# A change to a kernel

A Trainium2 kernel in raw Bass. Each change is traced through the code before it is run; then its result is given, and at the end why.

## The inputs

From the reference program:

~~~python
D_MODEL = 1024
BATCH = 1
SEQ = 1024
DEPTH = 1
DEC_BATCH = 8
DEC_SEQ = 4
PAST_LEN = 8192
PAGE_SIZE = 128
N_META = 16
CHUNK = 64
EPS = 1e-6
SSM_EXPAND = 2
D_INNER = SSM_EXPAND * D_MODEL
SSM_HEAD_DIM = 64
SSM_HEADS = D_INNER // SSM_HEAD_DIM
SSM_GROUPS = 4
SSM_STATE = 128
SSM_CONV = 4
SSM_XBC = D_INNER + 2 * SSM_GROUPS * SSM_STATE
GDN_HEADS = 8
GDN_DK = 128
GDN_DV = 128
GDN_CONV = 4
GDN_QKV = GDN_HEADS * (2 * GDN_DK + GDN_DV)
D_FF = 2816
FFN_CONV = 3
IN_SIZES = (D_INNER, SSM_XBC, SSM_HEADS, GDN_QKV, GDN_HEADS, GDN_HEADS, GDN_HEADS * GDN_DV, D_MODEL, D_MODEL)
IN_DIM = sum(IN_SIZES)
kernel_name = "hybrid_ssd_gdn_convffn_meta_step"
~~~

The reference program's inputs, by name, type and shape:

~~~text
x_prompt: float32 [1, 1024, 1024]
x_sample: float32 [8, 4, 1024]
state_ssm: float32 [1, 8, 32, 64, 128]
state_ssm_conv: float32 [1, 8, 3, 3072]
state_gdn: float32 [1, 8, 8, 128, 128]
state_gdn_conv: float32 [1, 8, 3, 3072]
state_ffn_conv: float32 [1, 8, 2, 2816]
meta_tokens: float32 [16, 1024]
norm_mix_w: float32 [1, 1024]
w_in: float32 [1, 1024, 11312]
ssm_conv_w: float32 [1, 4, 3072]
ssm_conv_b: float32 [1, 3072]
ssm_dt_bias: float32 [1, 32]
ssm_a_log: float32 [1, 32]
ssm_d: float32 [1, 32]
ssm_norm_w: float32 [1, 2048]
gdn_conv_w: float32 [1, 4, 3072]
gdn_dt_bias: float32 [1, 8]
gdn_a_log: float32 [1, 8]
gdn_norm_w: float32 [1, 128]
w_ssm_out: float32 [1, 2048, 1024]
w_gdn_out: float32 [1, 1024, 1024]
w_o: float32 [1, 1024, 1024]
norm_ffn_w: float32 [1, 1024]
w_up: float32 [1, 1024, 5632]
ffn_conv_w: float32 [1, 3, 2816]
ffn_conv_b: float32 [1, 2816]
w_down: float32 [1, 2816, 1024]
norm_f_w: float32 [1024]
~~~

## The kernel

This version passes the check below. Parts that the changes do not touch are left out, as marked.

~~~python
from contextlib import ExitStack, contextmanager
import numpy as np
import concourse.bass as bass
from concourse import mybir
ALU = mybir.AluOpType
ACT = mybir.ActivationFunctionType
AX = mybir.AxisListType.X
F32 = mybir.dt.float32
F32R = mybir.dt.float32r
BF16 = mybir.dt.bfloat16
P = 128
DM = 1024
KD = DM // P
META, SEQ, NB, NT = 16, 1024, 8, 4
TP = META + SEQ
TS = NB * NT
T = TP + TS
C = 104
# ... lines 19 to 21 left out
HG = 8
H = HS + HG
DI = HS * PS
XT, GT = 24, 24
ZT, OT = 16, 8
NTILE = XT + GT + ZT + OT + 16
NSCAN = XT + GT + ZT + OT
W4 = 4
FF, FT, W3 = 2816, 22, 3
EPS = 1e-6
# ... lines 32 to 41 left out
        self.sem, self.per = nc.alloc_semaphore(name), per
    def at(self, rnd, k=None):
        return self.per * rnd + (self.per if k is None else k) + 1
    def ahead(self, rnd):
        return self.per * rnd + 1
class Loads:
    def __init__(self, nc, name, places, dmas=1, primed=0):
        self.sems = [nc.alloc_semaphore(f"{name}{i}") for i in range(places)]
        self.dmas, self.primed = dmas, primed
    def prime(self, eng):
        for s in self.sems:
            eng.sem_inc(s, self.primed)
    def at(self, rnd):
        return 16 * self.dmas * (rnd + 1) + self.primed
    def ahead(self, rnd):
        return 16 * self.dmas * rnd + self.primed
def prime(eng, *events):
    for e in events:
        eng.sem_inc(e.sem, 1)
# ... lines 61 to 72 left out
def norm_phase(nc, tag, x, w_in, ones, hi=None, lo=None, out=None, x_in=None, con=None, masks=None):
    with phase(nc) as ctx:
        sb = allocator(ctx, nc)
        CN = NCOL[0][1]
        sq, v = sb(f"{tag}_sq", [P, 2, KD, CN]), sb(f"{tag}_v", [P, 2, KD, CN])
        w, eps, lnv, rstd = (sb(f"{tag}_{n}", s) for n, s in (("w", [P, KD]), ("eps", [P, 1]), ("ln", [P, 3, CN]),
# ... lines 79 to 85 left out
        eps_set, squared, folded, summed, ln_done, rstd_done, scaled, hi_done, lo_done = (
# ... lines 87 to 114 left out
        def _(act):
# ... lines 116 to 125 left out
            act.wait_ge(eps_set.sem, eps_set.at(0))
            for n, (c0, cn) in enumerate(NCOL):
# ... lines 128 to 130 left out
                act.activation(lnv[:, n, 0:cn], ps[:, n, 0:cn], ACT.Ln, bias=eps[:, 0:1], scale=1.0 / DM).then_inc(ln_done.sem, 1)
# ... lines 132 to 139 left out
        def _(dve):
            prime(dve, eps_set, folded, scaled, lo_done)
            dve.memset(eps[:, :], EPS).then_inc(eps_set.sem, 1)
# ... lines 143 to 191 left out
def gates_phase(nc, d, hi, lo, tab, con, sums):
    NCH = NC + 1
    with phase(nc) as ctx:
# ... lines 195 to 254 left out
        def _(act):
# ... lines 256 to 270 left out
            act.activation(tab["E"][0:C, :, :], acc[0:C, :, :], ACT.Exp).then_inc(ev["decays_done"].sem, 1)
# ... lines 272 to 282 left out
        def _(dve):
# ... lines 284 to 289 left out
            dve.memset(raw[:, :, :], 0.0).then_inc(ev["zeroed"].sem, 1)
# ... lines 291 to 293 left out
            dve.wait_ge(ev["zeroed"].sem, ev["zeroed"].at(0, 1))
# ... lines 295 to 339 left out
            dve.scalar_tensor_tensor(out=tab["nBE"][0:C, :, :], in0=tab["beta"][0:C, :, :], scalar=-1.0,
                                     in1=tab["E"][0:C, :, HS:H], op0=ALU.mult, op1=ALU.mult).then_inc(ev["be_done"].sem, 1)
# ... lines 342 to 345 left out
def project_phase(nc, d, hi, lo, scratch, sums, first, sel):
    CT = XT + GT
    UW, UP = 3 + TP + 7 * NB, TP + 7 * NB
    with phase(nc) as ctx:
# ... lines 350 to 359 left out
        consts_in = Loads(nc, "p_consts_in", 1, 3)
# ... lines 361 to 381 left out
        def _(sp):
# ... lines 383 to 385 left out
            sp.dma_start(cw[:, :, :], d["conv_w"]).then_inc(consts_in.sems[0], 16)
            sp.dma_start(cb[:, :], d["conv_b"]).then_inc(consts_in.sems[0], 16)
            sp.dma_start(old[:, :, :], d["conv_old"]).then_inc(consts_in.sems[0], 16)
            def store(m, u, i, kind):
# ... lines 390 to 394 left out
                sp.dma_start(scratch[bass.ds(m, 1)].rearrange("a p n -> p a n"), O[:, u:u + 1, :]).then_inc(stored.sems[u], 16)
            def body(m, u, i, kind):
                if not isinstance(m, int):
                    sp.wait_ge(lo_done[u].sem, lo_done[u].at(i))
                    sp.dma_start(w[:, u:u + 1, :, :],
                                         d["w_in"][bass.ds(m + 2, 1)].rearrange("a p k n -> p a k n")).then_inc(w_in.sems[u], 16)
                store(m, u, i, kind)
            def load_first(kind):
                if kind == "sigmoid":
                    for u in range(2):
                        sp.wait_ge(stored.sems[u], stored.at(NSCAN // 2 - 1))
                    sp.dma_start(sel[3 * H:3 * H + 3, :, :], sums[:, 0:C].rearrange("(a h) n -> a h n", a=3)).then_inc(
                        first_in.sems[0], 16)
                    sp.dma_start(first[:, :, :], scratch[0:NSCAN, :, 0:C].rearrange("m p n -> p m n")).then_inc(
# ... lines 409 to 474 left out
        def _(dve):
# ... lines 476 to 480 left out
            dve.wait_ge(consts_in.sems[0], consts_in.at(0))
# ... lines 482 to 486 left out
            def body(m, u, i, kind):
# ... lines 488 to 494 left out
                dve.tensor_scalar(Y[:, u, 0, 0:UP], U[:, u, 0:UP], cw[:, bass.ds(m, 1), 0:1],
                                            cb[:, bass.ds(m, 1)], ALU.mult, ALU.add).then_inc(tap[u].sem, 1)
# ... lines 497 to 504 left out
        def _(pool):
            prime(pool, *old_put, *new_got)
            pool.wait_ge(consts_in.sems[0], consts_in.at(0))
            with pool.Fori(0, CT // 2) as i:
                for u in range(2):
                    pool.wait_ge(tap[u].sem, tap[u].ahead(i))
                    pool.tensor_copy(
                        seqs(U[:, u, :])[:, :, 0:3],
                        old[:, bass.ds(2 * i + u, 1), :].rearrange("p a (b t) -> p (a b) t", t=3)).then_inc(old_put[u].sem, 1)
                    pool.wait_ge(evacuated[u].sem, evacuated[u].at(i))
                    pool.tensor_copy(new[:, bass.ds(2 * i + u, 1), 0:3], U[:, u:u + 1, TP:TP + 3]).then_inc(new_got[u].sem, 1)
                    pool.tensor_copy(
                        new[:, bass.ds(2 * i + u, 1), 3:27].rearrange("p a (b t) -> p (a b) t", t=3),
                        seqs(U[:, u, :])[:, :, 4:7]).then_inc(new_got[u].sem, 1)
EARLY = (XT - G) * 4 * TS + (NSCAN - XT + G) * TS
def early_views(early):
    flat = early[:, :, :].rearrange("p m n -> p (m n)")
    n = (XT - G) * 4 * TS
    return (flat[:, 0:n].rearrange("p (m a i) -> p m a i", a=4, i=TS),
            flat[:, n:EARLY].rearrange("p (m i) -> p m i", i=TS))
def scan_phase(nc, d, tab, con, scratch, mixed, sums, chunk0):
# ... lines 526 to 530 left out
    XG, ZG = HPG * PS, NHB * P
    tag = "scan"
    with phase(nc) as ctx:
# ... lines 534 to 536 left out
        sel = [con["selT"], buf("sel", [P, H, C], BF16)]
        cd = [chunk0, buf("chunk1", [P, NSCAN, c])]
# ... lines 539 to 543 left out
        CW = P
        D, X, TL = buf("D", [P, 2, 2, HG // 2, CW]), buf("X", [P, HG // 2, CW]), buf("TL", [P, HG // 2, CW])
        mat = buf("mat", [P, 2, HG // 2, c])
        ss, rs, lg, be = buf("ss", [P, 3, HG]), buf("rs", [P, 2, 2, HG]), buf("lg", [P, 3, HG]), buf("os", [P, 5, HG])
        ors, eps = buf("ors", [P, HG]), buf("eps", [P, 1])
# ... lines 549 to 554 left out
        S = buf("S", [P, 1, HG, P])
# ... lines 556 to 559 left out
        def both(which, pair, l, m=c):
            w = 1 << l
            n = CW if w > 16 else c // (2 * w) * 2 * w
            t = D[0:m, which, 0, pair, 0:CW]
            step = HG // 2 * CW
            return bass.AP(tensor=t.tensor, offset=t.offset, ap=[list(t.ap[0]), [2 * w, n // (2 * w)], [step + w, 2], [1, w]])
        def both_half(which, hb):
            t = D[0:c, which, 0, 2 * hb, 0:CW]
# ... lines 568 to 576 left out
            return c - (1 << l) if 2 << l > c else c // 2
        A, B, E_ = (0, 1), (2, 3), (4, 5, 6, 7)
        PAIR = B + A
        def upper(hb):
            return dec[0:c, hb, :, :].rearrange("p (x y) i -> p x y i", y=2)[:, 0::2, :, :]
        def halves(ap):
            return ap.rearrange("p (x y) i -> p x y i", y=2)
# ... lines 584 to 597 stand in the diff
        m_segL, a_decL, a_id, a_R = E("m_segL"), E("a_decL"), E("a_id"), E("a_R", 4 * (nl - 1))
        v_C, v_D1, v_D2 = E("v_C", 2), E("v_D1", 2), E("v_D2", 2)
        m_KS, m_VN, m_QS, m_AV, m_SU, m_oT = (E("m_KS", 2), E("m_VN", 2), E("m_QS", 2), E("m_AV", 2),
                                              E("m_SU", 2), E("m_oT", 2))
        m_x, m_B, m_CB, m_sseg, m_in, m_inter, m_h, m_z, m_yT = (
            E("m_x", 4), E("m_B"), E("m_CB"), E("m_sseg", 8), E("m_in", 4), E("m_inter", 4), E("m_h", 4),
            E("m_z", 4), E("m_yT", 4))
        a_qsq, a_k, a_ksq, a_ln, a_rs, a_kT, a_kbT, a_dec = (
            E("a_qsq"), E("a_k", 2), E("a_ksq"), E("a_ln"), E("a_rs"), E("a_kT", 2), E("a_kbT", 2), E("a_dec", 2))
        a_X, a_vn, a_osq, a_oln, a_ors, a_on = (E("a_X", 4 * nl), E("a_vn", 2), E("a_osq"), E("a_oln"), E("a_ors"),
                                              E("a_on"))
        a_B, a_cb, a_sdec, a_ysq, a_yln, a_yrs, a_x, a_yn = (E("a_B"), E("a_cb"), E("a_sdec", 8), E("a_ysq", 4), E("a_yln"),
                                                        E("a_yrs"), E("a_x", 4), E("a_yn", 4))
        v_vb, v_ss, v_kn, v_kbn, v_AT, v_qk, v_T, v_TTn = (
            E("v_vb", 2), E("v_ss", 2), E("v_kn"), E("v_kbn"), E("v_AT", 2), E("v_qk", 2),
            E("v_T", 4 * nl), E("v_TTn", 4 * nl))
        v_res, v_o1, v_o2, v_S0, v_S1, v_oq, v_oss, v_yg = (
            E("v_res", HG), E("v_o1", 2), E("v_o2", 2), E("v_S0"), E("v_S1", 2), E("v_oq"), E("v_oss"),
            E("v_yg", 2))
        v_xdt, v_wg, v_y1, v_tmp, v_y2, v_h0, v_h1, v_yz, v_ys = (
            E("v_xdt", 4), E("v_wg", 8), E("v_y1", 4), E("v_tmp", 4), E("v_y2", 4), E("v_h0", 4),
            E("v_h1", 4), E("v_yz", 4), E("v_ys", 4))
        v_rq, v_oqs = E("v_rq"), E("v_oqs")
        p_y0 = E("p_y0", 4)
        p_kw, p_mat, p_wx = E("p_kw"), E("p_mat", 2 * levels), E("p_wx", 4)
# ... lines 623 to 630 left out
        def at(tile, t, n=c):
            return tab[tile][0:n, bass.ds(t, 1), :].rearrange("p a m -> p (a m)")
        def decay(t, lo_, hi_):
            return tab["EL"][:, bass.ds(t, 1), lo_:hi_]
        @block.sync
        def _(sp):
            sp.dma_start(drow[:, :], d["ssm_d"].to_broadcast([P, HS])).then_inc(consts_in.sems[0], 16)
            sp.dma_start(snw[:, :], d["ssm_norm"]).then_inc(consts_in.sems[0], 16)
            sp.dma_start(gnw[:, :], d["gdn_norm"]).then_inc(consts_in.sems[0], 16)
# ... lines 640 to 647 stand in the diff
                sp.dma_start(mixed[:, :, bass.ds(t * C, C)].rearrange("m p n -> p m n"),
# ... lines 649 to 660 stand in the diff
            sp.dma_start(sel[0][3 * H:3 * H + 3, :, 0:TS], sums[:, TP:T].rearrange("(a h) n -> a h n", a=3)).then_inc(
                next_in.sems[0], 16)
            sp.dma_start(rest, scratch[XT - G:NSCAN, :, TP:T].rearrange("m p n -> p m n")).then_inc(next_in.sems[0], 16)
            for a in range(4):
                sp.dma_start(rep[:, :, a, :], scratch[0:XT - G, :, TP:T].rearrange("m p n -> p m n")).then_inc(next_in.sems[0], 16)
            sp.wait_ge(v_S1.sem, v_S1.at(NC - 1))
            sp.wait_ge(v_h1.sem, v_h1.at(NC - 1))
            sp.dma_start(d["gdn_new"][0], S[:, 0, :, :].rearrange("p h v -> p (h v)")).then_inc(state_out.sems[0], 16)
# ... lines 669 to 676 left out
        def _(pe):
            prime(pe, m_sseg, m_inter, m_in, m_h, m_z, m_k, m_x, m_v, m_B, m_CB, m_qss, m_seg, m_segL, m_kT, m_kbT, m_G,
                  m_QK, m_T, m_X, m_dTT, m_KS, m_VN, m_QS, m_AV, m_SU, m_yT, m_oT)
            ident = con["ident"]
            def turn(place, bk, tile):
                for k in range(4):
                    ins = pe.transpose(ps[0:c, bk, k * P:(k + 1) * P], cd[place][:, tile + k, :], ident[:, :])
                return ins
            def k_in(u, r):
                pe.wait_ge(loaded.sems[u], 8 * (r - u) + 16)
# ... lines 687 to 696 left out
            def body(t, u, r, first, last):
                ch = cd[u]
                def decays(bk, heads, hidden):
                    out = ps[0:c, bk, 0:4 * c]
                    pe.matmul(out, tab["naccT"][0:3 * H + 3, bass.ds(t * C, c)], heads, start=True, stop=False)
                    return pe.matmul(out, con["identb"][0:c, 0:c], hidden[0:c, 0:4 * c], start=False, stop=True)
                def of(head):
                    return sel[u][0:3 * H + 3, head:head + 4, 0:c]
                def ssd_decays(g, half):
                    n = 2 * g + half
                    if n >= 2:
                        pe.wait_ge(v_wg.sem, v_wg.at(r, n - 1))
# ... lines 709 to 712 left out
                def ssd_inter(g):
                    if g:
                        pe.wait_ge(v_yz.sem, v_yz.at(r, g))
                        pe.wait_ge(v_h1.sem, v_h1.ahead(r))
                    else:
                        pe.wait_ge(v_xdt.sem, v_xdt.at(r))
                        pe.wait_ge(a_x.sem, a_x.at(r))
                        pe.wait_ge(v_h1.sem, v_h1.ahead(r))
# ... lines 721 to 723 left out
                def ssd_inside(g):
                    if g:
                        pe.wait_ge(v_h1.sem, v_h1.at(r, g))
                    else:
                        pe.wait_ge(v_xdt.sem, v_xdt.at(r))
                    for half in range(2):
                        pe.wait_ge(v_wg.sem, v_wg.at(r, 2 * g + half + 1))
                        for k in range(4):
                            ins = pe.matmul(ps[0:c, E_[2], (4 * half + k) * PS:(4 * half + k + 1) * PS],
                                            wg[0:c, half, k, :], xdt[0:c, g * HPG + 4 * half + k, :],
                                            start=True, stop=True)
# ... lines 735 to 740 stand in the diff
                    pe.wait_ge(a_B.sem, a_B.at(r))
                    pe.wait_ge(v_y1.sem, v_y1.at(r, g + 1))
                    lhs = btok[0:c, g, :]
                    pe.matmul(ps[:, E_[2], :], lhs, wx[0:c, g * HPG:(g + 1) * HPG, :].rearrange(
                        "p h v -> p (h v)"), start=True, stop=True).then_inc(m_h.sem, 1)
                def turn_in(bk, tile):
                    return turn(u, bk, tile)
# ... lines 748 to 753 left out
                pe.wait_ge(loaded.sems[u], 8 * (r - u) + 16)
# ... lines 755 to 761 left out
                for g in range(G):
                    if first:
                        pe.wait_ge(a_k.sem, a_k.at(r))
                        pe.wait_ge(v_ss.sem, v_ss.at(r))
# ... lines 766 to 768 left out
                    if g == 1:
                        pe.wait_ge(a_dec.sem, a_dec.at(r, 1))
                        decays(A[0], sel[u][0:3 * H + 3, HS:H, 0:c].rearrange("p (x y) i -> p x y i", y=4)[:, :, 2:4, :],
                               early).then_inc(m_segL.sem, 1)
                pe.wait_ge(v_xdt.sem, v_xdt.at(r, 1))
                pe.wait_ge(a_x.sem, a_x.at(r, 1))
                turn_in(E_[0], 16).then_inc(m_B.sem, 1)
                pe.wait_ge(v_xdt.sem, v_xdt.at(r, 2))
# ... lines 777 to 789 left out
                pe.wait_ge(v_vb.sem, v_vb.at(r))
# ... lines 791 to 800 left out
                for hb in range(2):
                    pe.wait_ge(p_mat.sem, p_mat.at(r, hb + 1))
# ... lines 803 to 812 left out
                for l in range(nl):
                    g = l + 1
                    end = l == nl - 1
                    for pair in range(4):
                        hb = pair // 2
                        pe.wait_ge(p_mat.sem, p_mat.at(r, 2 * (l + 1) + hb + 1))
# ... lines 819 to 830 left out
                    if l == 3 and not last:
                        pe.wait_ge(v_wg.sem, v_wg.at(r))
                        k_in(1 - u, r + 1)
                    if l == 4 and not last:
                        pe.wait_ge(v_h1.sem, v_h1.at(r))
                        q_sizes(r + 1)
                    for pair in range(4):
# ... lines 838 to 845 left out
                        lhs = D[0:c, 1, 0, pair, 0:64] if end else TL[0:c, pair, 0:m]
# ... lines 847 to 849 left out
                        pe.matmul(ps[0:m, bk, 2 * P:2 * P + n], X[0:c, pair, 0:m],
                                  late_columns(D[0:c, 1, 1, pair, :], l + 1) if end else TL[0:c, pair, 0:n],
# ... lines 852 to 860 left out
                pe.wait_ge(zeroed.sem, zeroed.at(0))
                def with_state(bk, hb, plain):
                    for n in range(NHB):
                        hd = NHB * hb + n
                        ins = pe.matmul(ps[0:c, bk, n * P:(n + 1) * P], plain(hd),
                                        S[:, 0, hd, :], start=True, stop=True)
# ... lines 867 to 870 left out
                for hb in range(2):
# ... lines 872 to 874 left out
                    four(A[hb], hb, P, lambda n: D[0:c, (1, 0)[n % 4 // 2], 1, 2 * (n // 4) + n % 2, 0:c], lambda n: res[0:c, n, :]).then_inc(m_VN.sem, 1)
                for hb in range(2):
                    with_state(B[hb], hb, lambda n: ch[:, 24 + n, :]).then_inc(m_QS.sem, 1)
# ... lines 878 to 880 left out
                for hb in range(2):
                    pe.wait_ge(v_o1.sem, v_o1.at(r, hb + 1))
                    pe.wait_ge(p_kw.sem, p_kw.at(r))
                    four(B[hb], hb, P, lambda m: kw[0:c, m, :],
                                 lambda m: vn[0:c, m, :]).then_inc(m_SU.sem, 1)
                for g in range(G):
                    pe.wait_ge(a_yn.sem, a_yn.at(r, g + 1))
                    if g == 3:
                        pe.wait_ge(v_yz.sem, v_yz.at(r))
                    if g == 2:
                        pe.wait_ge(v_h1.sem, v_h1.at(r))
                        if not last:
                            pe.wait_ge(v_ss.sem, v_ss.at(r + 1, 1))
                    if g < 2 and not last:
                        pe.wait_ge(a_k.sem, a_k.at(r + 1, g + 1))
                    transpose_bank(pe, ps[:, E_[g], :], [
                        y[0:c, g * HPG + 2 * n:g * HPG + 2 * n + 2, :].rearrange("p h v -> p (h v)")
# ... lines 898 to 904 stand in the diff
            turn_out(last_round)
        @block.scalar
        def _(act):
# ... lines 908 to 914 stand in the diff
                    act.wait_ge(m_k.sem, m_k.at(r, hb + 1))
                    act.wait_ge(v_kn.sem, v_kn.ahead(r))
                    act.activation(kraw[0:c, NHB * hb:NHB * hb + NHB, :], bank(E_[hb], NHB, P)[0:c], ACT.Copy).then_inc(a_k.sem, 1)
                act.wait_ge(m_qss.sem, m_qss.ahead(r))
                act.activation(qsq[:, :, :], cd[u][:, 24:32, :], ACT.Square).then_inc(a_qsq.sem, 1)
            def k_squares(r):
                act.wait_ge(a_k.sem, a_k.at(r))
# ... lines 922 to 924 left out
            def kq_log(r):
                act.wait_ge(v_ss.sem, v_ss.at(r))
                act.activation(lg[0:c, 0:2, :], ss[0:c, 0:2, :], ACT.Ln, bias=eps[0:c, 0:1]).then_inc(a_ln.sem, 1)
# ... lines 928 to 930 left out
            def out_scale(r):
                act.wait_ge(v_oqs.sem, v_oqs.at(r))
                act.activation(lg[0:c, 2, :], be[0:c, 3, :], ACT.Ln, bias=eps[0:c, 0:1]).then_inc(a_oln.sem, 1)
# ... lines 934 to 940 left out
            def body(t, u, r, first, last):
                ch = cd[u]
# ... lines 943 to 954 left out
                for g in range(G):
                    act.wait_ge(v_xdt.sem, v_xdt.at(r, g + 1))
# ... lines 957 to 966 left out
                act.wait_ge(v_wg.sem, v_wg.ahead(r))
# ... lines 968 to 1003 left out
                for g in range(G):
                    act.wait_ge(v_yz.sem, v_yz.at(r, g + 1))
                    if g:
                        act.wait_ge(a_ysq.sem, a_ysq.at(r, g))
                    act.wait_ge(v_tmp.sem, v_tmp.at(r))
                    act.wait_ge(v_y2.sem, v_y2.at(r))
# ... lines 1010 to 1014 left out
                act.activation(yss[0:c, 2, :], yss[0:c, 0, :], ACT.Ln, bias=eps[0:c, 0:1], scale=1.0 / XG).then_inc(a_yln.sem, 1)
# ... lines 1016 to 1023 left out
                for g in range(G):
                    yg = y[0:c, g * HPG:(g + 1) * HPG, :]
                    act.activation(yg, yg, ACT.Copy, scale=yss[0:c, 3, g:g + 1]).then_inc(a_yn.sem, 1)
                act.wait_ge(v_o2.sem, v_o2.at(r))
                act.wait_ge(m_VN.sem, m_VN.at(r))
                act.activation(sqr[0:c, :, :], o[0:c, :, :], ACT.Square).then_inc(a_osq.sem, 1)
                if not last:
                    identities(r + 1)
# ... lines 1032 to 1057 stand in the diff
                dve.wait_ge(m_qss.sem, m_qss.at(r))
                dve.tensor_copy(ss[0:c, 1, :], ps[0:c, E_[2], 0:HG]).then_inc(v_ss.sem, 1)
                dve.wait_ge(a_ksq.sem, a_ksq.at(r))
                dve.tensor_reduce(ss[0:c, 0, :], sqr[0:c, :, :], AX, ALU.add).then_inc(v_ss.sem, 1)
            def scale_k(u, r):
                dve.wait_ge(a_rs.sem, a_rs.at(r))
                dve.wait_ge(m_kT.sem, m_kT.ahead(r))
                dve.wait_ge(p_kw.sem, p_kw.ahead(r))
# ... lines 1066 to 1078 left out
            def gate_out(r, place):
                for hb in range(2):
                    gate = cd[place][:, XT + GT + ZT + NHB * hb:XT + GT + ZT + NHB * hb + NHB, :]
# ... lines 1082 to 1084 left out
            def body(t, u, r, first, last):
                ch = cd[u]
                def group(buf_, g):
                    return buf_[0:c, g * HPG:(g + 1) * HPG, :]
                def ssd_weights(g):
                    for half in range(2):
# ... lines 1091 to 1097 left out
                        dve.tensor_tensor(wg[0:c, half, :, :], bank(E_[half], 4, c)[0:c],
                                          bmid(cbs[0:c, g, :], 4), ALU.mult).then_inc(v_wg.sem, 1)
                def ssd_inter_scale(g):
                    dve.wait_ge(m_inter.sem, m_inter.at(r, g + 1))
                    if g:
                        dve.wait_ge(v_y2.sem, v_y2.at(r, g))
                    else:
                        dve.wait_ge(a_ysq.sem, a_ysq.ahead(r))
                    dve.tensor_tensor(tmp[0:c, :].rearrange("p (h v) -> p h v", v=PS), bank(E_[3], HPG, PS)[0:c],
                                               bcast(at("E", t)[:, g * HPG:(g + 1) * HPG], PS), ALU.mult).then_inc(v_tmp.sem, 1)
                def ssd_inside_add(g):
                    dve.wait_ge(m_in.sem, m_in.at(r, g + 1))
                    dve.wait_ge(p_y0.sem, p_y0.at(r, g + 1))
                    dve.tensor_tensor(group(y, g), group(y, g), bank(E_[2], HPG, PS)[0:c], ALU.add).then_inc(v_y1.sem, 1)
                def ssd_state_decay(g):
                    hg = h[:, g * HPG:(g + 1) * HPG, :]
                    el = bcast(decay(t, g * HPG, (g + 1) * HPG).rearrange("p a h -> p (a h)"), PS)
                    dve.tensor_tensor(hg, hg, el, ALU.mult).then_inc(v_h0.sem, 1)
                def ssd_inter_add(g):
                    dve.wait_ge(v_y1.sem, v_y1.at(r, g + 1))
                    dve.wait_ge(v_tmp.sem, v_tmp.at(r, g + 1))
                    dve.tensor_tensor(group(y, g), group(y, g), tmp[0:c, :].rearrange("p (h v) -> p h v", v=PS),
                                              ALU.add).then_inc(v_y2.sem, 1)
                def ssd_state_add(g):
                    dve.wait_ge(v_h0.sem, v_h0.at(r, g + 1))
                    dve.wait_ge(m_h.sem, m_h.at(r, g + 1))
                    hv = h[:, g * HPG:(g + 1) * HPG, :].rearrange("p h v -> p (h v)")
                    dve.tensor_tensor(hv, hv, ps[:, E_[2], :], ALU.add).then_inc(v_h1.sem, 1)
                def ssd_gate(g):
                    dve.wait_ge(m_z.sem, m_z.at(r, g + 1))
                    dve.wait_ge(v_y2.sem, v_y2.at(r, g + 1))
                    dve.tensor_tensor(group(y, g), group(y, g), bank(E_[3], HPG, PS)[0:c], ALU.mult).then_inc(v_yz.sem, 1)
                beta = at("beta", t)
                for g in range(G):
                    dve.wait_ge(m_x.sem, m_x.at(r, g + 1))
                    dve.wait_ge(m_in.sem, m_in.ahead(r))
                    dve.wait_ge(p_wx.sem, p_wx.ahead(r))
                    dve.tensor_tensor(group(xdt, g), bank(E_[g], HPG, PS)[0:c],
                                               bcast(at("dt", t)[:, g * HPG:(g + 1) * HPG], PS), ALU.mult).then_inc(v_xdt.sem, 1)
# ... lines 1137 to 1140 left out
                for hb in range(2):
                    dve.wait_ge(m_v.sem, m_v.at(r, hb + 1))
                    dve.tensor_tensor(vb[0:c, heads(hb), :], bank(B[hb], NHB, P)[0:c],
                                              bcast(beta[:, heads(hb)], P), ALU.mult).then_inc(v_vb.sem, 1)
# ... lines 1145 to 1149 left out
                for hb in range(2):
                    dve.wait_ge(a_dec.sem, a_dec.at(r, hb + 1))
                    dve.wait_ge(m_G.sem, m_G.at(r, hb + 1))
                    dve.wait_ge(p_mat.sem, p_mat.ahead(r))
# ... lines 1154 to 1173 left out
                for hb in range(2):
                    dve.wait_ge(p_mat.sem, p_mat.at(r, hb + 1))
# ... lines 1176 to 1182 left out
                for l in range(nl):
                    end, w = l == nl - 1, 2 << l
                    for pair in range(4):
# ... lines 1186 to 1189 left out
                        for which, done, start in ((0, v_T, v_D1), (1, v_TTn, v_D2)):
# ... lines 1191 to 1195 left out
                            if end:
                                to = late_columns(D[0:m, which, 1, pair, :], l + 1)
# ... lines 1198 to 1212 left out
                for hb in range(2):
                    dve.wait_ge(m_KS.sem, m_KS.at(r, hb + 1))
                    dve.wait_ge(v_vb.sem, v_vb.at(r))
                    dve.wait_ge(v_ss.sem, v_ss.at(r if last else r + 1))
                    for n in range(NHB):
                        hd = NHB * hb + n
                        dve.scalar_tensor_tensor(
                            out=res[0:c, hd, :], in0=bank(B[hb], NHB, P)[0:c, n, :],
                            scalar=tab["nBE"][0:c, bass.ds(t, 1), hd:hd + 1], in1=vb[0:c, hd, :],
                            op0=ALU.mult, op1=ALU.add).then_inc(v_res.sem, 1)
                dve.wait_ge(v_res.sem, v_res.at(r))
                for hb in range(2):
                    dve.wait_ge(m_QS.sem, m_QS.at(r, hb + 1))
                    dve.tensor_tensor(o[0:c, heads(hb), :], bank(B[hb], NHB, P)[0:c],
                                              bcast(at("E", t)[:, HS + NHB * hb:HS + NHB * hb + NHB], P), ALU.mult).then_inc(v_o1.sem, 1)
                dve.tensor_tensor(S[:, 0, :, :], S[:, 0, :, :], bcast(decay(t, HS, H)[:, 0, :], P), ALU.mult).then_inc(v_S0.sem, 1)
# ... lines 1229 to 1234 left out
                for hb in range(2):
                    dve.wait_ge(m_SU.sem, m_SU.at(r, hb + 1))
                    dve.tensor_tensor(S[:, 0, heads(hb), :], S[:, 0, heads(hb), :], bank(B[hb], NHB, P),
                                              ALU.add).then_inc(v_S1.sem, 1)
                if not last:
                    scale_k(1 - u, r + 1)
                dve.tensor_tensor(be[0:c, 2, :], rs[0:c, u, 1, :], rs[0:c, u, 1, :], ALU.mult).then_inc(v_rq.sem, 1)
                for g in range(G):
# ... lines 1243 to 1257 stand in the diff
                    for hb in range(2):
                        hs = slice(2 * hb, 2 * hb + 2)
                        if l == 0:
                            pool.wait_ge(v_C.sem, v_C.at(r, hb + 1))
                            pool.wait_ge(m_X.sem, m_X.ahead(r))
                        elif l == 1:
                            pool.wait_ge(m_X.sem, m_X.ahead(r))
# ... lines 1265 to 1269 left out
                        pool.tensor_tensor(mat[0:c, l % 2, hs, :], AT[0:c, 4 * hb:4 * hb + 2, :], bmid(lev[0:c, l, :], 2),
                                                    ALU.mult).then_inc(p_mat.sem, 1)
                for g in range(G):
                    pool.wait_ge(v_xdt.sem, v_xdt.at(r, g + 1))
                    pool.wait_ge(m_h.sem, m_h.ahead(r))
                    hs = slice(g * HPG, (g + 1) * HPG)
                    pool.tensor_tensor(wx[0:c, hs, :], xdt[0:c, hs, :], bcast(at("W", t)[:, hs], PS), ALU.mult).then_inc(p_wx.sem, 1)
                    pool.wait_ge(a_x.sem, a_x.at(r, g + 1))
                    pool.tensor_tensor(y[0:c, hs, :], y[0:c, hs, :], bcast(drow[0:c, hs], PS), ALU.mult).then_inc(p_y0.sem, 1)
# ... lines 1279 to 1282 left out
                pool.tensor_tensor(kw[0:c, :, :], kn[0:c, :, :], bcast(at("W", t)[:, HS:H], P), ALU.mult).then_inc(p_kw.sem, 1)
            chunks(pool, body)
def run_phase(nc, d, tab, con, mixed, early):
    c, HB, XG = TS, HG // 2, HPG * PS
    RING, HALF = 5, NB // 2
# ... lines 1288 to 1297 left out
    sel = con["selT"]
    with phase(nc) as ctx:
# ... lines 1300 to 1306 left out
        D, X, TL = buf("D", [P, 2, 2, HB, c]), buf("X", [P, HB, c]), buf("TL", [P, HB, c])
        mat = buf("mat", [P, 2, HB, c])
        ss, rs, lg, be = buf("ss", [P, 3, HG]), buf("rs", [P, 2, HG]), buf("lg", [P, 3, HG]), buf("os", [P, 5, HG])
# ... lines 1310 to 1318 left out
        S, h, kwm = buf("S", [P, NB, HG, P]), buf("h", [P, RING, HALF, XG]), buf("kwm", [P, 2, HG, P], F32R)
# ... lines 1320 to 1334 left out
        def blocks(which, pair):
            t = D[0:c, which, 0, pair, 0:c]
            return bass.AP(tensor=t.tensor, offset=t.offset, ap=[list(t.ap[0]), [4, c // 4], [HB * c + 2, 2], [1, 2]])
        def columns(which, hb):
            t = D[0:c, which, 0, 2 * hb, 0:c]
# ... lines 1340 to 1352 left out
        consts_in, state_in, state_out, mixed_out = sem("consts_in"), sem("state_in"), sem("state_out"), sem("mixed_out")
# ... lines 1354 to 1365 left out
        v_rep, v_tab, v_ss, v_kss, v_kn, v_xdt, v_B, v_cm, v_kq, v_kr, v_vr, v_kbn, v_vb = (
            sem(n) for n in ("v_rep", "v_tab", "v_ss", "v_kss", "v_kn", "v_xdt", "v_B", "v_cm", "v_kq", "v_kr", "v_vr", "v_kbn", "v_vb"))
        v_AT, v_C, v_qk, v_wx, v_D1, v_D2, v_wg, v_o1, v_T, v_TTn, v_res = (
            sem(n) for n in ("v_AT", "v_C", "v_qk", "v_wx", "v_D1", "v_D2", "v_wg", "v_o1", "v_T", "v_TTn", "v_res"))
        v_tmp, v_y1, v_y2, v_yz, v_o2, v_h0, v_h1, v_rq, v_oss, v_oqs, v_oms = (
            sem(n) for n in ("v_tmp", "v_y1", "v_y2", "v_yz", "v_o2", "v_h0", "v_h1", "v_rq", "v_oss", "v_oqs", "v_oms"))
        v_oq, v_on, v_yg, v_yms, v_S1, v_ys = (sem(n) for n in ("v_oq", "v_on", "v_yg", "v_yms", "v_S1", "v_ys"))
        p_zero, p_wx, p_y0, p_mat, p_kw, p_h0 = (sem(n) for n in ("p_zero", "p_wx", "p_y0", "p_mat", "p_kw", "p_h0"))
        block = ctx.enter_context(nc.Block())
        @block.sync
        def _(sp):
# ... lines 1377 to 1380 left out
            sp.dma_start(drow[:, :], d["ssm_d"].to_broadcast([P, HS])).then_inc(consts_in, 16)
            sp.dma_start(snw[:, :], d["ssm_norm"]).then_inc(consts_in, 16)
            sp.dma_start(gnw[:, :], d["gdn_norm"]).then_inc(consts_in, 16)
# ... lines 1384 to 1387 left out
            for j in range(2 * G):
                sp.wait_ge(v_h1, 2 * (j + 1))
# ... lines 1390 to 1396 left out
            for b in range(0, NB, 2):
                sp.wait_ge(v_S1, b + 2)
                sp.dma_start(d["gdn_new"][1 + b:3 + b].rearrange("b p n -> p b n"),
                             S[:, b:b + 2, :, :].rearrange("p b h v -> p b (h v)")).then_inc(state_out, 16)
# ... lines 1401 to 1405 left out
        def _(pe):
# ... lines 1407 to 1450 left out
            def ssd_inside(g):
                pe.wait_ge(v_wg, g + 1)
# ... lines 1453 to 1456 left out
            def ssd_update(g):
                pe.wait_ge(v_wx, g + 1)
                pe.wait_ge(a_bm, NB * (g + 1))
                for pair in range(HALF):
                    n = HALF * g + pair
                    if n > 1:
                        pe.wait_ge(v_h1, n - 1)
# ... lines 1464 to 1481 left out
            for g in range(G):
                if g < 2:
                    pe.wait_ge(a_k, g + 1)
                elif g == 2:
                    pe.wait_ge(v_ss, 1)
# ... lines 1487 to 1504 left out
            for hb in range(2):
                pe.wait_ge(v_vb, hb + 1)
# ... lines 1507 to 1519 left out
            for hb in range(2):
                pe.wait_ge(p_mat, hb + 1)
# ... lines 1522 to 1526 left out
            for pair in range(4):
                pe.wait_ge(p_mat, 3 + pair // 2)
# ... lines 1529 to 1553 left out
            pe.wait_ge(p_kw, 1)
# ... lines 1555 to 1558 left out
            for g in range(G):
                if g + 1 < G:
                    pe.wait_ge(v_tmp, g + 1)
# ... lines 1562 to 1565 left out
                    pe.wait_ge(v_y1, g + 1)
                    ssd_inside(g + 1)
                    pe.wait_ge(v_yz, g + 1)
# ... lines 1569 to 1580 left out
            for b in range(NB):
                pe.wait_ge(a_kwm, b + 1)
                if b < 2:
                    pe.wait_ge(v_h1, HALF * G - 1 + b)
# ... lines 1585 to 1589 left out
                if b == 3:
                    pe.wait_ge(v_yz, G)
# ... lines 1592 to 1600 left out
        def _(act):
# ... lines 1602 to 1613 left out
            act.wait_ge(v_ss, 2)
            act.activation(lg[0:c, 0:2, :], ss[0:c, 0:2, :], ACT.Ln).then_inc(a_ln, 1)
            act.wait_ge(a_ln, 1)
            act.activation(rs[0:c, :, :], lg[0:c, 0:2, :], ACT.Exp, scale=-0.5).then_inc(a_rs, 1)
            def x_rows(g):
                act.wait_ge(v_xdt, g + 1)
                act.activation(y[0:c, g * HPG:(g + 1) * HPG, :], bank(E_[g], HPG, PS)[0:c], ACT.Copy).then_inc(a_x, 1)
            def ssd_decay(g):
                act.wait_ge(m_sseg, g + 1)
                if g:
                    act.wait_ge(v_wg, g)
                act.activation(sdec[0:c, :, :], bank(E_[0], HPG, c)[0:c], ACT.Exp).then_inc(a_sdec, 1)
            def weights_hi(g):
                act.wait_ge(p_wx, g + 1)
# ... lines 1628 to 1644 left out
            def size(g):
                act.wait_ge(v_yz, g + 1)
# ... lines 1647 to 1688 left out
            for g in range(G - 1):
# ... lines 1690 to 1692 left out
                if g == 1:
                    act.wait_ge(v_oms, 1)
                    act.activation(lg[0:c, 2, :], ss[0:c, 2, :], ACT.Ln).then_inc(a_oln, 1)
# ... lines 1696 to 1953 left out
class Splitter:
# ... lines 1955 to 1959 left out
        self.loaded = Loads(nc, f"{tag}_w_in", ahead)
        self.hi_done, self.lo_done, self.used = (Event(nc, f"{tag}_{n}") for n in ("w_hi", "w_lo", "w_used"))
    def load(self, sp, s, unit, place):
        if not (isinstance(s, int) and s < self.ring):
            sp.wait_ge(self.lo_done.sem, self.lo_done.ahead(s - self.ring + 1))
        sp.dma_start(self.raw[:, place:place + 1, :, :],
                     self.source[bass.ds(unit, 1)].rearrange("a p k n -> p a k n")).then_inc(self.loaded.sems[place], 16)
# ... lines 1967 to 1987 left out
def deep_phase(nc, tag, source, ku, nu, w_in, groups, gates, hi, lo):
    CN = NCOL[0][1]
# ... lines 1990 to 2121 left out
def down_phase(nc, d, source, x, ones, raw):
    CN, ku, nu = NCOL[0][1], FT // 2, 2
    total, pairs, last = 3 * KD * nu, KD // 2, len(NCOL) - 1
    with phase(nc) as ctx:
# ... lines 2126 to 2129 left out
        w, eps = sb("down_nw", [P, KD]), sb("down_eps", [P, 1])
# ... lines 2131 to 2135 left out
        y_hi, y_lo, eps_set, cleared, summed, ln_done, rstd_done = (Event(nc, f"down_{n}") for n in (
# ... lines 2137 to 2172 left out
        def _(pool):
            prime(pool, cleared, *added)
            def load(n):
                c0, cn = NCOL[n]
                for y in range(nu):
                    if n:
                        pool.wait_ge(y_lo.sem, y_lo.at(nu * (n - 1) + y))
                    pool.dma_start(raw[:, y, :, 0:cn], source[y * ku:(y + 1) * ku, :, c0:c0 + cn].rearrange(
                        "k p n -> p k n")).then_inc(raw_in.sems[y], 16)
# ... lines 2182 to 2284 left out
def residual_phase(nc, d, hi, lo, x, ones, f_hi, f_lo, w, rstd):
    CN, pairs, last = NCOL[0][1], KD // 2, len(NCOL) - 1
    with phase(nc) as ctx:
        sb = allocator(ctx, nc)
        ring = Splitter(nc, sb, "wo", d["w_o"], KD)
        sq, acc, v, eps = sb("wo_sq", [P, 2, CN]), sb("wo_acc", [P, 2, CN]), sb("wo_v", [P, 2, CN]), sb("wo_eps", [P, 1])
# ... lines 2291 to 2295 left out
        eps_set, cleared, summed, ln_done, rstd_done = (Event(nc, f"wo_{n}") for n in (
# ... lines 2297 to 2427 left out
def up_phase(nc, d, hi, lo, ffn, x, w, rstd, first):
    UW, UP = 2 + TP + 6 * NB, TP + 6 * NB
    with phase(nc) as ctx:
# ... lines 2431 to 2437 left out
        consts_in, stored, new_out = Loads(nc, "u_consts_in", 1, 3), Loads(nc, "u_stored", 1, primed=16), Loads(nc, "u_new_out", 1)
# ... lines 2439 to 2613 left out
def program(nc, d):
    scratch = nc.dram_tensor("projected", [NTILE, P, T], F32, kind="Internal").ap()
    mixed = nc.dram_tensor("mixed", [ZT + OT, P, T], F32, kind="Internal").ap()
    sums = nc.dram_tensor("decay_sums", [3 * H, T], BF16, kind="Internal").ap()
    with ExitStack() as whole:
# ... lines 2619 to 2621 left out
        with ExitStack() as to_scan:
            sb = allocator(to_scan, nc)
            tab = {"E": sb("t_E", [P, NC + 1, H]), "W": sb("t_W", [P, NC + 1, H]), "EL": sb("t_EL", [P, NC + NB, H]),
                   "dt": sb("t_dt", [P, NC + 1, HS]), "beta": sb("t_beta", [P, NC + 1, HG]),
                   "nBE": sb("t_nBE", [P, NC + 1, HG]),
                   "naccT": sb("t_naccT", [P, T], BF16)}
            scanned = to_scan.enter_context(ExitStack())
            with ExitStack() as to_project:
# ... lines 2630 to 2640 left out
                chunk0 = scanned.enter_context(nc.sbuf_tensor("chunk0", [P, NSCAN, C], F32, side="right"))
# ... lines 2642 to 2668 left out
    at = np.cumsum([0, DI, XT * P, HS, GT * P, HG, HG, HG * P, DM, DM])
# ... lines 2670 to 2717 left out
~~~

## The check

Each version is built for the chip and then run in the instruction-level simulator with its race detector on. The run must end, and the outputs must be finite and agree with the reference within bounds. A version can fail by a data race, a semaphore race, a deadlock, NaN or inf, wrong values, a read of memory that it has not written, or a refusal by the build. The simulator fills memory that was never written with NaN and refuses most reads of bytes that still belong to an earlier tile. The race detector takes semaphore waits and drains, with what follows from them, as order. Queue order serves between TensorE's matmuls and transposes, except in the row-tile case below; on another engine it does not order a compute instruction's write after an earlier compute instruction's read, whatever the distance. It also counts as data races, when nothing orders them, two engines on one PSUM bank and 32-partition quadrant, reads included; two matmuls from different row tiles of one tiling mode into one bank and quadrant; and two Pool instructions in which different Q7 cores both read or both write the same 16 partitions, the cores being counted from each operand's start partition. A wait on an engine's compute instruction covers its earlier compute instructions. Most reads of SBUF or PSUM bytes last written under another tensor's name are refused, padding included.

## Change 1, to the kernel above

~~~diff
--- before.py
+++ after.py
@@ -584,14 +584,14 @@
         def E(name, per=1):
             return Event(nc, f"{tag}_{name}", per)
         nl = levels - 1
-        loaded = Loads(nc, f"{tag}_loaded", len(cd))
+        loaded, gates_in = Loads(nc, f"{tag}_loaded", len(cd)), Loads(nc, f"{tag}_gates_in", len(cd))
         sums_in = Loads(nc, f"{tag}_sums_in", len(cd))
         stored = Loads(nc, f"{tag}_stored", len(cd))
         consts_in = Loads(nc, f"{tag}_consts_in", 1, 3)
         state_out = Loads(nc, f"{tag}_S_out", 1)
         h_out = Loads(nc, f"{tag}_h_out", 1)
         next_in = Loads(nc, f"{tag}_next_in", 1, 6)
-        zeroed = E("zeroed", 1)
+        zeroed, eps_set, sel_copied = E("zeroed", 3), E("eps_set"), E("sel_copied")
         m_k, m_v, m_qss, m_seg, m_kT, m_kbT = E("m_k", 2), E("m_v", 2), E("m_qss"), E("m_seg", 2), E("m_kT", 2), E("m_kbT", 2)
         m_G, m_QK, m_T, m_X, m_dTT = (E("m_G", 2), E("m_QK", 2), E("m_T", 2), E("m_X", 4 * nl),
                                             E("m_dTT", 4 * nl))
@@ -640,8 +640,11 @@
             def load(t, u):
                 sp.dma_start(sel[u][3 * H:3 * H + 3, :, :], sums[:, bass.ds(t * C, C)].rearrange(
                     "(a h) n -> a h n", a=3)).then_inc(sums_in.sems[u], 16)
-                sp.dma_start(cd[u][:, :, :], scratch[0:NSCAN, :, bass.ds(t * C, C)].rearrange(
+                sp.dma_start(cd[u][:, 0:XT + GT, :], scratch[0:XT + GT, :, bass.ds(t * C, C)].rearrange(
                     "m p n -> p m n")).then_inc(loaded.sems[u], 16)
+            def load_gates(t, u):
+                sp.dma_start(cd[u][:, XT + GT:, :], scratch[XT + GT:NSCAN, :, bass.ds(t * C, C)].rearrange(
+                    "m p n -> p m n")).then_inc(gates_in.sems[u], 16)
             def store(t, u):
                 sp.wait_ge(v_yg.sem, v_yg.at(t))
                 sp.wait_ge(v_ys.sem, v_ys.at(t))
@@ -649,12 +652,16 @@
                                        cd[u][:, XT + GT:, :]).then_inc(stored.sems[u], 16)
             sp.sem_inc(loaded.sems[0], 16)
             sp.sem_inc(sums_in.sems[0], 16)
+            sp.sem_inc(gates_in.sems[0], 16)
             load(1, 1)
+            load_gates(1, 1)
             with sp.Fori(0, NC // 2 - 1) as i:
                 for u in range(2):
+                    sp.wait_ge(m_QS.sem, m_QS.at(2 * i + u))
+                    load(2 * i + u + 2, u)
                     store(2 * i + u, u)
                     sp.wait_ge(stored.sems[u], stored.at(i))
-                    load(2 * i + u + 2, u)
+                    load_gates(2 * i + u + 2, u)
             store(NC - 2, 0)
             sp.wait_ge(stored.sems[0], stored.at(NC // 2 - 1))
             rep, rest = early_views(cd[0])
@@ -735,6 +742,8 @@
                     ins.then_inc(m_in.sem, 1)
                 def ssd_gate(g):
                     pe.wait_ge(v_tmp.sem, v_tmp.at(r, g + 1))
+                    if g == 0:
+                        pe.wait_ge(gates_in.sems[u], 8 * (r - u) + 16)
                     turn_in(E_[3], XT + GT + 4 * g).then_inc(m_z.sem, 1)
                 def ssd_state(g):
                     pe.wait_ge(p_wx.sem, p_wx.at(r, g + 1))
@@ -898,7 +907,7 @@
                         for n in range(4)], c, ident).then_inc(m_yT.sem, 1)
             k_in(0, 0)
             q_sizes(0)
-            pe.wait_ge(zeroed.sem, zeroed.at(0))
+            pe.wait_ge(sel_copied.sem, sel_copied.at(0))
             chunks(pe, body)
             pe.wait_ge(a_on.sem, a_on.at(last_round))
             pe.wait_ge(v_o2.sem, v_o2.at(last_round))
@@ -908,7 +917,6 @@
             prime(act, a_sdec, a_qsq, a_ksq, a_B, a_cb, a_ln, a_rs, a_dec, a_ysq, a_yln, a_yrs, a_x, a_yn, a_osq, a_oln,
                   a_ors, a_on, a_k, a_kT, a_kbT, a_X, a_vn, a_decL, a_id, a_R)
             act.preload_act_table_set("natural_log_exp_and_others")
-            act.wait_ge(zeroed.sem, zeroed.at(0))
             def k_and_q(u, r):
                 act.wait_ge(loaded.sems[u], 8 * (r - u) + 16)
                 for hb in range(2):
@@ -1032,26 +1040,21 @@
             def identities(r):
                 out = D[0:c, :, :, :, 0:c].rearrange("p a s h i -> p (a s h) i")
                 act.activation(out, bmid(con["ident"][0:c, 0:c], 2 * HG), ACT.Copy).then_inc(a_id.sem, 1)
-            identities(0)
             k_and_q(0, 0)
             k_squares(0)
+            act.wait_ge(eps_set.sem, eps_set.at(0))
             kq_log(0)
             kq_scale(0, 0)
+            act.wait_ge(zeroed.sem, zeroed.at(0, 1))
+            identities(0)
             chunks(act, body)
             out_scale(last_round)
         @block.vector
         def _(dve):
-            prime(dve, zeroed, v_wg, v_tmp, v_y1, v_h0, v_y2, v_h1, v_yz, v_xdt, v_vb, v_ss,
+            prime(dve, eps_set, sel_copied, v_wg, v_tmp, v_y1, v_h0, v_y2, v_h1, v_yz, v_xdt, v_vb, v_ss,
                   v_kn, v_kbn, v_AT, v_C, v_D1, v_D2, v_qk, v_T, v_TTn, v_res, v_o1, v_S0, v_o2,
                   v_S1, v_rq, v_oqs, v_oq, v_oss, v_ys, v_yg)
-            dve.memset(ss[:, :, :], 1.0)
-            dve.memset(eps[:, :], EPS)
-            dve.memset(D[:, :, :, :, :], 0.0)
-            dve.tensor_copy(sel[1][0:3 * H, :, :], sel[0][0:3 * H, :, :])
-            dve.memset(S[:, :, :, :], 0.0)
-            dve.memset(h[:, :, :], 0.0).then_inc(zeroed.sem, 1)
-            dve.wait_ge(consts_in.sems[0], consts_in.at(0))
-            dve.wait_ge(zeroed.sem, zeroed.at(0))
+            dve.memset(eps[:, :], EPS).then_inc(eps_set.sem, 1)
             def heads(hb):
                 return slice(NHB * hb, NHB * hb + NHB)
             def kq_sizes(r):
@@ -1243,15 +1246,20 @@
                     dve.wait_ge(m_yT.sem, m_yT.at(r, g + 1))
                     dve.tensor_tensor(ch[:, XT + GT + 4 * g:XT + GT + 4 * g + 4, :], bank(E_[g], 4, c),
                                               bcast(snw[:, 4 * g:4 * g + 4], c), ALU.mult).then_inc(v_ys.sem, 1)
+            dve.tensor_copy(sel[1][0:3 * H, :, :], sel[0][0:3 * H, :, :]).then_inc(sel_copied.sem, 1)
             kq_sizes(0)
             scale_k(0, 0)
+            dve.wait_ge(consts_in.sems[0], consts_in.at(0))
+            dve.wait_ge(zeroed.sem, zeroed.at(0, 3))
             chunks(dve, body)
             mean_square(last_round)
             out_factor(last_round, last_place)
             gate_out(last_round, last_place)
         @block.gpsimd
         def _(pool):
-            prime(pool, p_y0, p_mat, p_wx, p_kw)
+            prime(pool, zeroed, p_y0, p_mat, p_wx, p_kw)
+            for tile in (D[:, :, :, :, :], S[:, :, :, :], h[:, :, :]):
+                pool.memset(tile, 0.0).then_inc(zeroed.sem, 1)
             pool.wait_ge(consts_in.sems[0], consts_in.at(0))
             def body(t, u, r, first, last):
                 def mask(l):
~~~

### Trace

1. The diff in order.
 - 584: adds `gates_in` (two semaphores); `zeroed` becomes per 3; adds `eps_set`, `sel_copied`.
 - 640: `load` narrows to tiles 0:48 of `cd[u]`; `load_gates` moves tiles 48:72.
 - 649: `gates_in.sems[0]` is primed; the loop waits `m_QS`, then loads ahead of `store`.
 - 735: PE waits `gates_in` in `ssd_gate(0)`.
 - 898: PE's wait before `chunks` moves from `zeroed` to `sel_copied`.
 - 908 and 1032: ACT drops its early `zeroed` wait, gains `eps_set`, and runs `identities(0)` after `kq_scale`.
 - 1032: DVE keeps only the `eps` memset; the `ss` memset goes.
 - 1243: DVE copies `sel`, runs `kq_sizes` and `scale_k`, then waits `consts_in` and `zeroed`; Pool zeroes `D`, `S`, `h`.

2. Semaphore values. `at` gives `per*rnd + k + 1`. Pool primes `zeroed` to 1, then three memsets raise it to 2, 3, 4. ACT waits `at(0, 1)` = 2, which is `D`. DVE waits `at(0, 3)` = 4. The unchanged PE wait `zeroed.at(0)` before `with_state` is now 3+1 = 4, so `S` is covered. `eps_set` and `sel_copied` each reach 2 and are waited at 2.

3. Load counts. `loaded.sems[0]` is primed to 16, and one DMA per load adds 16: 32 for t=2, 48 for t=4. PE waits `8 * (r - u) + 16`: r=0 gives 16, r=1,u=1 gives 16, r=2 gives 32, r=9,u=1 gives 80. With NC = 1040/104 = 10, buffer 1 receives t=1,3,5,7,9, five loads, 80. `gates_in` counts identically. One DMA per semaphore is in flight, so the Trainium skill's DMA page warning about two in-flight DMAs sharing one semaphore does not bite.

4. Does `load(2i+u+2, u)` overwrite tiles still being read? It waits `m_QS.at(r)` = 2r+3, the second QS matmul group; for r=0 that is 3, for r=7 it is 17. QS itself reads `ch[:, 24 + n]`, q. K turns and v turns precede it. The B and C tiles of the SSD part are used by `turn_in(16)`, `ssd_inter` and the CB products. At `l == 4` PE waits `v_h1.at(r)`; c=104 with halving levels gives `end` at a later l, and the state adds require every `m_h`, with each group's inter product earlier since it needs the old `h`. So those reads precede QS. After QS the printed PE reads are `kw`, `vn` and `y`. Lines 867-870 and 878-880 are unseen. ACT's `Square` of `cd[u][:, 24:32, :]` produces `a_qsq`, consumed for the q sizes before that round's scaling, hence before QS.

5. Are rows 120:123 of `sel[u]` still read when the same load replaces them? `decays` feeds `m_seg`, `m_segL`, `m_sseg`. `v_wg.at(r)` is waited at `l == 3`, and `wg` comes after all eight `m_sseg` groups; the other two feed matrices used earlier. All are before QS on PE, and the page rule on PE states matmuls complete in program order.

6. Could the gate tiles be read before they land? PE turns tile `XT + GT + 4 * g` into `m_z`; the wait sits under `g == 0`, and later groups follow in the PE queue. DVE's `gate_out` reads tiles 64:72 and comes after DVE's own `m_z.at(r, g + 1)` waits for that round, which follow PE's `gates_in` wait. The v_ys write to tiles 48:64 is in the same chain. Chunk 0 holds all 72 tiles from the projection phase: `scratch[0:NSCAN, :, 0:C]`. That chain orders DVE without a wait of its own.

7. WAR on gates: `load_gates` waits `stored.at(i)` after `store`, which waits `v_yg` and `v_ys`. `store` reads 48:72 while `load` writes 0:48, which are disjoint.

8. Can SP stall the ring? Trip i=0,u=0: m_QS of round 0, load t=2, `store(0)` waits `v_yg.at(0)`, produced during round 1. Up to there round 1 needs no load beyond `load(1,1)` and `load_gates(1,1)`, issued before the loop. Trip u=1: m_QS of round 1, load t=3, `store(1)` needs round 2, whose gates were issued in the previous trip. Last trip i=3,u=1: `store(7)` needs round 8, gates already issued. No cycle appears.

9. `h` on first use: PE's `v_h1.ahead(0)` is 1, met by the prime alone. Does that let PE read unzeroed `h`? `ssd_inter(0)` also waits `v_xdt.at(0)`, and DVE writes `xdt` in `chunks`, after its wait for `zeroed` 4. The path Pool, DVE, PE closes it.

10. `D`: Pool zeroes all 128 columns; ACT writes identities only after value 2; DVE touches `D` only in body, after 4. PE reads `D` behind `a_id` or DVE results, both downstream of Pool. Moving `identities(0)` after `kq_scale` puts round 0 in the order of later rounds, where `identities(r + 1)` runs near the body's end; the individual `a_id` waits are in left-out lines.

11. Removed `ss` memset: `kq_log` reads `ss[0:c, 0:2, :]`; DVE writes row 1 and row 0, each raising `v_ss`, waited in full. Row 2 is not in a printed read of this phase; `out_scale` reads `be`. `eps` is read on ACT only, first after `eps_set`.

12. Start order: DVE copies `sel` rows 0:120, while the DMA writes 120:123. `scale_k(0,0)` needs `p_kw.ahead(0)` = 1, primed by Pool before its memsets. PE's early `k_in(0,0)` and `q_sizes(0)` use neither `sel` nor zeroed tiles. ACT's `k_and_q` needs only primes and PE. No mutual wait.

13. Pool operands are SBUF only, so the no-PSUM rule holds; the memsets write distinct tiles from partition 0. The same five-dim `D` pattern was given to DVE's memset.

14. Weighing: no certain fault found. The riskiest access is the early overwrite of `cd[u]` tiles 0:48 and `sel[u]`; `sp.wait_ge(m_QS.sem, m_QS.at(2 * i + u))` closes it, with `v_h1.at(r)` at `l == 4` behind it. The unseen lines leave some residual chance of a data race. The forecast is that the check passes.

Verdict before the run: it passes the check (chance of passing: 84 in 100).

### Result

The version passed the check. It also gave the right result on a Trainium2 chip.

## Why change 1 passed

A near version failed with a data race:

~~~text
RaceCondition: Single-core race (core 0)
WRITE(scan_ss) without proper synchronization with prior op WRITE(scan_ss) which is DVE instruction #362, but this WRITE is only synchronized with DVE instructions through #361.
Prior Instruction I-5536 : DVE Memset out=[dt.float32@scan_ss_set:[[24, 128], [1, 24]]] mode=Const constant=1065353216 
Current Instruction I-5540 : DVE TensorCopy wait:S[scan_m_qss]>=2 out=[dt.float32@scan_ss_set+8:[[24, 104], [1, 8]]] in=[dt.float32@scan_ps_set+3072:[[4096, 104], [1, 8]]]  update:S[scan_v_ss]++1
~~~

From that version to this one:

~~~diff
--- before.py
+++ after.py
@@ -1055,5 +1055,4 @@
                   v_kn, v_kbn, v_AT, v_C, v_D1, v_D2, v_qk, v_T, v_TTn, v_res, v_o1, v_S0, v_o2,
                   v_S1, v_rq, v_oqs, v_oq, v_oss, v_ys, v_yg)
-            dve.memset(ss[:, :, :], 1.0)
             dve.memset(eps[:, :], EPS).then_inc(eps_set.sem, 1)
             def heads(hb):
@@ -1251,4 +1250,5 @@
             kq_sizes(0)
             scale_k(0, 0)
+            dve.wait_ge(consts_in.sems[0], consts_in.at(0))
             dve.wait_ge(zeroed.sem, zeroed.at(0, 3))
             chunks(dve, body)
~~~

The easiest place to break is the head of the DVE block. The passing kernel ran `dve.memset(ss[:, :, :], 1.0)` without an increment, but `dve.wait_ge(zeroed.sem, zeroed.at(0))` on a later DVE memset covered it. The change moves zeroing to Pool, and DVE's `zeroed` wait now follows `kq_sizes(0)`. It would no longer precede the first write of `ss`, nor would a wait on Pool's increments cover a DVE memset.

The near version kept the memset. Its message names that Memset (I-5536, DVE #362) against the TensorCopy I-5540 at byte 8*4 under `scan_ss`, which is row 1. The copy waits only `S[scan_m_qss]>=2`, and that chain reaches DVE only through #361. The deciding rule comes from the check and message: DVE queue order does not order the two writes.

Here the memset is gone, so no earlier write in this phase remains to be ordered. The fill is not needed: the two `v_ss` writes fill rows 0 and 1 before `kq_log` reads them, and no printed scan line reads row 2. Harm of the near version on a chip: not run.

The trace in hindsight. The forecast was right. Step 11 decided it: rows 0 and 1 are filled before `kq_log`, so `ss` needs no memset. It tested only the missing fill; the write-after-write hazard that keeping the memset would bring was not considered. Recounted: `zeroed` 2 and 4, 80 for both load counters at round 9, `m_QS` 3 and 17, rows 120:123 of `sel`. Steps 4, 8, 10 and 12 rested partly on left-out lines: other PE reads, where `v_yg` is produced, the `a_id` waits, and the bodies of `k_in` and `q_sizes`. The pass settles those doubts for the checker, as well as the unseen row 2; the chip's right result is a separate observation.

To carry over. When an initialising memset loses a later same-engine wait that covered it, check every following write of that tile on that engine for a wait that still covers it, as well as whether any read needs the fill.
